# A change to a kernel

A Trainium2 kernel in raw Bass. Each change is traced through the code before it is run; then its result is given, and at the end why.

## The inputs

From the reference program:

~~~python
D_MODEL = 1024
BATCH = 1
SEQ = 256
DEPTH = 2
N_META = 16
D_CONV = 512
CONV_A_WIDTH = 3
DN_HEADS = 4
DN_HEAD_DIM = 128
DN_DIM = DN_HEADS * DN_HEAD_DIM
DN_CONV_WIDTH = 4
DN_CHUNK = 64
D_MIX = D_CONV + DN_DIM
IN_DIM = 3 * D_CONV + 4 * DN_DIM + 2 * DN_HEADS
SWA_HEADS = 16
SWA_KV_HEADS = 4
SWA_HEAD_DIM = 64
SWA_WINDOW = 128
SWA_BLOCK = 128
D_FF = 2816
FFN_CONV_WIDTH = 3
EPS = 1e-6
N_EVEN = (DEPTH + 1) // 2
N_ODD = DEPTH // 2
N_HEADS = 16
HEAD_DIM = D_MODEL // N_HEADS
D_FF_2 = 4 * D_MODEL
N_MIXERS = 2
N_A_LAYERS = (DEPTH + 1) // 2
N_B_LAYERS = DEPTH // 2
NUM_BUCKETS = 32
MAX_DISTANCE = 128
MOBA_BLOCK = 256
MOBA_TOPK = 3
MOBA_Q_CHUNK = 64
DSA_Q_LORA = 256
DSA_KV_LORA = 256
IDX_HEADS = 8
IDX_DIM = 64
DSA_TOPK_MAX = 256
DSA_Q_CHUNK = 128
DSA_IN_DIM = DSA_Q_LORA + DSA_KV_LORA + IDX_DIM + IDX_HEADS
NEG = -1e30
_drawn_inputs = setup_inputs
def setup_inputs(seed=0):
    out = dict(first_inputs(seed))
    for name, value in second_inputs(seed + 1).items():
        if name != "x":
            out[name + "_2"] = value
    return out
def setup_inputs(seed=0):
    import zlib
    import numpy as np
    out = dict(_drawn_inputs(seed))
    spreads = {}
    factors = {'swa_q_norm_w': 5.555,
     'swa_k_norm_w': 5.458,
     'swa_sinks': 8.0,
     'dsa_g_q_2': 3.002,
     'dsa_g_kv_2': 4.969}
    for name, (base, spread) in spreads.items():
        noise = np.random.default_rng([zlib.crc32(name.encode()), seed]).standard_normal(out[name].shape)
        drawn = base * np.exp(spread * noise) if base else spread * noise
        out[name] = __import__('jax').numpy.asarray(drawn.astype(out[name].dtype))
    for name, factor in factors.items():
        out[name] = (out[name] * factor).astype(out[name].dtype)
    return out
~~~

## The kernel

This version passes the check below. Parts that the changes do not touch are left out, as marked.

~~~python
from contextlib import ExitStack
import numpy as np
import concourse.bass as bass
from concourse import mybir
F32 = mybir.dt.float32
F32R = mybir.dt.float32r
ALU = mybir.AluOpType
ACT = mybir.ActivationFunctionType
AX_X = mybir.AxisListType.X
P = 128
D = 1024
KD = D // P
META = 16
SEQ = 256
T = META + SEQ
DFF = 2816
DFF2 = 4096
GATES = DFF // P
# ... lines 19 to 22 left out
HEADS = 16
# ... lines 24 to 27 left out
LINEARS = (
    ("mix_in", 29, KD, 1, 1), ("mix_out", 8, KD, 1, 1),
    ("up0", 2 * GATES, KD, 1, 1), ("down0", 8, GATES, 2, 1),
    ("swa_in", 12, KD, 1, 1), ("swa_out", 8, KD, 1, 1),
    ("up1", 2 * GATES, KD, 1, 1), ("down1", 8, GATES, 2, 1),
    ("moba_in", 24, KD, 1, 1), ("moba_out", 8, KD, 1, 1),
    ("mlp_up0", DFF2 // P, KD, 1, 1), ("mlp_down0", 8, DFF2 // P, 4, 1),
    ("dsa_in", 6, KD, 1, 1), ("dsa_q", 12, 2, 1, 4), ("dsa_kv", 16, 2, 1, 4),
    ("dsa_out", 8, KD, 1, 1),
    ("mlp_up1", DFF2 // P, KD, 1, 1), ("mlp_down1", 8, DFF2 // P, 4, 1),
# ... lines 38 to 41 left out
SLOT = GATES // 2 * P
PARAMS = (("attn_w", 16), ("ffn_w", 16), ("conv_a", 12), ("dn_conv", 48), ("dn_norm", 1),
          ("q_norm", 1), ("k_norm", 1), ("sinks", 16), ("ffn_conv", 2 * 3 * GATES),
          ("ln_attn", 16), ("ln_mlp", 16), ("g_q", 2), ("g_kv", 2), ("final", 8),
          ("a_log", 1), ("dt_bias", 1), ("rel", HEADS))
VLEN = 3 * P
CONSTS = (("ident", P), ("ones", P), ("levels", 7 * P), ("strict", P), ("incl", P),
          ("head64", 40), ("head128", 15), ("onehot", VLEN), ("swa1", T), ("swa0", META + P),
          ("meta", META), ("causal", 2 * P), ("future", VLEN))
# ... lines 51 to 75 left out
def build(nc, x_t, weights, params_d, consts_d, rel_scratch, out_t):
    ctx = ExitStack()
    with ctx:
        sems = {}
        def S(name):
            if name not in sems:
                sems[name] = ctx.enter_context(nc.semaphore(name))
            return sems[name]
# ... lines 84 to 101 left out
        h = sb("h", [P, KD, T])
        x_hi = sb("x_hi", [P, KD, T], F32R)
        x_lo = sb("x_lo", [P, KD, T], F32R)
        y_hi = sb("y_hi", [P, KD, T], F32R)
        y_lo = sb("y_lo", [P, KD, T], F32R)
# ... lines 107 to 119 left out
        relv = sb("relv", [HEADS, VLEN])
        u_at = top[0]
        u_end = words
        a_hi, at = place(u_at, "a_hi", [P, GATES, T], F32R)
        a_lo, _ = place(at, "a_lo", [P, GATES, T], F32R)
        m_hi, at = place(u_at, "m_hi", [P, DFF2 // P, SEQ], F32R)
        m_lo, _ = place(at, "m_lo", [P, DFF2 // P, SEQ], F32R)
        def U(specs, at):
            out = []
            for name, shape in specs:
                t, at = place(at, name, shape)
                out.append(t)
            assert at <= u_end, (specs[-1][0], at, u_end)
            return out
# ... lines 134 to 138 left out
        def prm_col(name, j=0, n=P):
            a = PARAM_AT[name][0] + j
            return prm[0:n, a:a + 1] if isinstance(a, int) else prm[0:n, bass.ds(a, 1)]
        bank = [ctx.enter_context(nc.psum_tensor(f"bank{i}", [P, 512], F32)) for i in range(8)]
        ident = C("ident")
# ... lines 144 to 150 left out
        y_hi_ready, y_lo_ready = S("y_hi_ready"), S("y_lo_ready")
        a_ready, a_hi_ready, a_lo_ready = S("a_ready"), S("a_hi_ready"), S("a_lo_ready")
# ... lines 153 to 159 stand in the diff
        NORMS = {"mix_in": 0, "up0": 1, "swa_in": 2, "up1": 3, "moba_in": 4, "mlp_up0": 5,
                 "dsa_in": 6, "mlp_up1": 7, "final": 8}
        Y0 = {"mix_out": 0, "swa_out": 8, "moba_out": 16, "dsa_q": 24, "dsa_out": 28}
        A0 = {"down0": 0, "down1": GATES, "mlp_down0": 2 * GATES,
              "mlp_down1": 2 * GATES + DFF2 // P}
        PAIR0 = {"up0": 0, "up1": GATES}
        ACT0 = {"up0": 0, "up1": GATES, "mlp_up0": 2 * GATES, "mlp_up1": 2 * GATES + DFF2 // P}
# ... lines 167 to 169 left out
        RESID = {"mix_out": "up0", "down0": "swa_in", "swa_out": "up1", "down1": "moba_in",
# ... lines 171 to 176 left out
        def cols(name, t=0):
            if name == "swa_out" or (name == "up1" and t % 2 == 0):
                return META - LAG, SEQ + LAG
            return (META, SEQ) if name in SECOND or name in ("up1", "down1") else (0, T)
# ... lines 181 to 194 left out
        fin, = U([("fin", [P, KD, SEQ])], u_at)
# ... lines 196 to 246 left out
        def norm_sum(pe, name):
            k = NORMS[name]
            a, n = (META, SEQ) if name in SECOND or name == "final" else (0, T)
# ... lines 250 to 252 left out
        def pe_linear(pe, name, tiles=None):
# ... lines 254 to 264 left out
            begun, chunk = {"swa_out": (2, SWA_EARLY), "moba_out": (3, MOBA_EARLY)}.get(name, (0, 0))
            for t in range(begun):
                pe_tile(pe, lin, t, ready=ready if t == 0 else None, part=(chunk, KD))
            for t in range(begun, min(4, tiles)):
# ... lines 269 to 272 left out
                if name == "mix_in" and t == 3:
                    pe.wait_ge(loaded, 16)
                    nc.tensor.matmul(bank[7][0:HEADS, 0:VLEN],
# ... lines 276 to 289 left out
        def act_std(act, name):
            k = NORMS[name]
            n = SEQ if name in SECOND or name == "final" else T
            act.wait_ge(ms_done, k + 1)
            nc.scalar.activation(std[:, 0:n], bank[4][:, 0:n], ACT.Sqrt, bias=eps[:, 0:1],
                                 scale=1.0 / D).then_inc(std_done, 1)
        def dve_rstd(dve, name):
            k = NORMS[name]
            n = SEQ if name in SECOND or name == "final" else T
            dve.wait_ge(std_done, k + 1)
            nc.vector.reciprocal(rstd[:, 0:n], std[:, 0:n]).then_inc(rstd_done, 1)
# ... lines 301 to 317 left out
        def pool_squares(pool, c):
# ... lines 319 to 323 left out
            if c == KD - 1:
# ... lines 325 to 372 left out
        def gated_slots(eng, name, slot_a, slot_b):
# ... lines 374 to 376 left out
            with eng.Fori(0, (GATES - 4) // 2) as i:
# ... lines 378 to 380 left out
            for j in (GATES - 2, GATES - 1):
                slot_a(j, 0)
                slot_b(j, 0)
        def conv_w(name, tap, j):
            return prm_col("ffn_conv", (0 if name == "up0" else 3 * GATES) + tap * GATES + j)
        def dve_gated(dve, name):
# ... lines 387 to 427 left out
            product(GATES - 1, 0)
            low(GATES - 1, 0)
        def act_gated(act, name):
# ... lines 431 to 456 left out
            silu(GATES - 1, 0)
            high(GATES - 1, 0)
        (qkv, zs, expb, decb, betab, a_t, qk_t, dm, bt, bv, braw, ba, g1, g2, g3, l2s, l2r, colsb,
# ... lines 460 to 467 stand in the diff
        sqb, _ = place(squares_at, "sqb", [P, 8, T])
        kd, _ = place(squares_at + 2 * 3 * 512, "kd", [P, 3, 512])
        oT = place(where[y_hi.name] + 4 * T, "oT", [P, 4, T])[0]
        pb, _ = place(u_at + 12 * T + 3 * 4 * T, "pb", [P, 2, 512])
        state, _ = place(squares_at + 3 * 3 * 512, "state", [P, 2, 4, P])
        xm, _ = place(u_at + 8 * T, "xm", [P, 2, 512])
        xt, _ = place(u_at + 12 * T + 2 * 4 * T, "xt", [P, 2, 512])
# ... lines 475 to 495 left out
        BC = (bank[0], bank[1], bank[2], bank[7])
# ... lines 497 to 516 left out
        def dve_mix(dve, name):
            lin = LIN[name]
            def conv(t, i, *between):
# ... lines 520 to 522 left out
                for (tap, done), other in zip(taps, between):
                    nc.vector.scalar_tensor_tensor(
                        out=cb[:, t % 2, :], in0=g[:, tap:tap + T], scalar=dn_w(tap, t + 4 * i),
                        in1=cb[:, t % 2, :], op0=ALU.mult, op1=ALU.add).then_inc(done, 1)
                    other()
                    if tap:
                        dve.wait_ge(done, t + 1 + 4 * i)
# ... lines 530 to 542 left out
            def plain(t, dst, n=P):
                wait_tile(dve, lin, t)
                nc.vector.tensor_tensor(dst, tile_bank(lin, t)[0:n, 0:T], rstd[0:n, :],
                                        ALU.mult).then_inc(evac_done, 1)
            def side(k):
# ... lines 548 to 556 left out
                if part == 1 and j:
                    y_low(dve, "mix_out", j - 1, av[:, (j - 1) % 2, :])
# ... lines 559 to 569 left out
                if k == SIDES - 1:
                    y_low(dve, "mix_out", 3, av[:, 1, :])
            mix_slots(dve, slot)
            dve.wait_ge(S("rel_done"), 1)
            nc.vector.tensor_tensor(relv[:], bank[7][0:HEADS, 0:VLEN], C("future", HEADS),
                                    ALU.add).then_inc(S("rel_ready"), 1)
            dve_rest(dve, lin.piece0 + BA + AHEAD)
            conv(QKV - 1, 0, nothing, lambda: plain(BA, braw[:, :], 36), nothing)
# ... lines 578 to 580 left out
            dve_link(dve, nc.vector.tensor_scalar(g3[0:4, :], braw[0:4, :], prm_col("dt_bias", 0, 4), 0.0,
                                                  ALU.add, ALU.max))
# ... lines 583 to 589 stand in the diff
                                             ALU.add).then_inc(S("rows_ready"), 1)
            dve_link(dve, nc.vector.tensor_scalar(g1[32:36, :], g1[32:36, :], 1.0, None, ALU.add))
            nc.vector.reciprocal(ba[32:36, :], g1[32:36, :]).then_inc(S("rows_ready"), 1)
# ... lines 593 to 596 left out
                "p (n k) -> p n k", n=2)).then_inc(S("cols_ready"), 1)
            for hd in range(4):
# ... lines 599 to 605 stand in the diff
                if f == 0:
                    dve.wait_ge(S("mix_silu"), QKV)
                nc.vector.scalar_tensor_tensor(
                    out=qkv[:, f, :], in0=qkv[:, f, :], scalar=P ** -0.5 if f < 4 else 1.0,
                    in1=BC[f % 4][:, 0:T], op0=ALU.mult, op1=ALU.mult).then_inc(S("bc_read"), 1)
# ... lines 611 to 625 left out
            for n, (t0, c) in enumerate(CH):
# ... lines 627 to 633 left out
                nc.vector.tensor_tensor(a3, a3, C("strict", c)[:, 0:c].unsqueeze(1).to_broadcast([c, 4, c]),
# ... lines 635 to 639 left out
                nc.vector.tensor_tensor(q3, q3, C("incl", c)[:, 0:c].unsqueeze(1).to_broadcast([c, 4, c]),
                                        ALU.mult).then_inc(S("qk_t_ready"), 1)
            side(7)
            for level, n in INVERSE:
# ... lines 644 to 647 left out
                if level == 1:
                    dve.wait_ge(bt_ready[n], 1)
                    nc.vector.tensor_tensor(by_head(xt_of(n)[0:c, 0:w]),
                                            ident[0:c, 0:c].unsqueeze(1).to_broadcast([c, 4, c]),
                                            by_head(bt[0:c, n, 0:w]), ALU.subtract).then_inc(xt_ready[n], 1)
# ... lines 653 to 665 left out
            for n, (t0, c) in enumerate(CH):
                if n:
                    dve.wait_ge(S("ks_done"), n)
                    for hd in range(4):
                        hs = slice(hd * P, (hd + 1) * P)
                        ins = nc.vector.scalar_tensor_tensor(
                            out=rr[0:c, hs], in0=bank[0][0:c, hs], scalar=negc[0:c, n, hd:hd + 1],
                            in1=bv[0:c, n, hs], op0=ALU.mult, op1=ALU.add)
# ... lines 674 to 694 left out
            nc.vector.reciprocal(l2r[0:4, :], l2s[0:4, :]).then_inc(S("on_ready"), 1)
            side(15)
            dve.wait_ge(S("oz_ready"), 4)
            for hd in range(4):
                dve.wait_ge(S("on_bc"), hd + 1)
                nc.vector.tensor_tensor(zs[:, hd, :], zs[:, hd, :], bank[4 + hd][:, 0:T],
                                        ALU.mult).then_inc(S("y_ready"), 1)
            for hd in range(4):
                y_low(dve, "mix_out", 4 + hd, zs[:, hd, :])
# ... lines 704 to 707 left out
        def act_mix(act, name):
# ... lines 709 to 727 left out
            def side(k):
# ... lines 729 to 734 left out
                elif part == 0 and j:
                    y_high(act, "mix_out", j - 1, av[:, (j - 1) % 2, :], j)
# ... lines 737 to 740 left out
                if k == SIDES - 1:
                    y_high(act, "mix_out", 3, av[:, 1, :], 4)
# ... lines 743 to 750 left out
            act_link(act, nc.scalar.activation(g1[0:4, :], braw[0:4, :], ACT.Abs,
                                               bias=prm_col("dt_bias", 0, 4)))
            act_link(act, nc.scalar.activation(g1[0:4, :], g1[0:4, :], ACT.Exp, scale=-1.0))
            nc.scalar.activation(g1[32:36, :], braw[32:36, :], ACT.Exp, scale=-1.0)
            nc.scalar.activation(small[0:4, 0:1], prm_col("a_log", 0, 4), ACT.Exp)
            nc.scalar.activation(g2[0:4, :], g1[0:4, :], ACT.Ln, bias=1.0).then_inc(S("gates_act"), 1)
# ... lines 757 to 759 left out
            nc.scalar.activation(l2s[:], bank[5][0:8, 0:T], ACT.Sqrt, bias=eps[0:8, 0:1],
                                 scale=1.0).then_inc(S("l2_std"), 1)
            side(4)
            for hd in range(4):
                act.wait_ge(S("bc_done"), hd + 1)
                nc.scalar.activation(decb[:, hd, :], BC[hd][:, 0:T], ACT.Copy).then_inc(
                    S("decb_ready"), 1)
                nc.scalar.activation(expb[:, hd, :], BC[hd][:, 0:T], ACT.Exp).then_inc(
# ... lines 768 to 780 left out
            for i, (x, n) in enumerate(ROWS):
# ... lines 782 to 786 left out
                for hd in range(4):
                    hs = slice(hd * P, (hd + 1) * P)
                    ins = nc.scalar.activation(
                        (bv if x == 8 else kd)[0:c, n, hs], bank[4 - 4 * (i % 2)][0:c, hs], ACT.Copy,
                        scale=colsb[0:c, n, 32 + hd:33 + hd] if x == 8 else kdc[0:c, n, hd:hd + 1])
                ins.then_inc(S("rows_read"), 1)
            for level, n in INVERSE:
# ... lines 794 to 796 left out
                dst = xm_of(n)[0:c, 0:w] if level == 1 else p_of(n)[0:c, 0:w]
                nc.scalar.activation(dst, INV_BANKS[n][0][0:c, 0:w], ACT.Copy).then_inc(p_ready[n], 1)
# ... lines 799 to 809 left out
            nc.scalar.activation(l2s[0:4, :], bank[5][0:4, 0:T], ACT.Sqrt, bias=eps[0:4, 0:1],
                                 scale=1.0 / P).then_inc(S("on_std"), 1)
            side(15)
            for hd in range(4):
                y_high(act, "mix_out", 4 + hd, zs[:, hd, :], 5 + hd)
# ... lines 815 to 817 left out
            act.wait_ge(S("y_ready"), count)
            nc.scalar.activation(y_hi[:, c, a:a + n], y, ACT.Copy).then_inc(y_hi_ready, 1)
# ... lines 820 to 825 stand in the diff
                                        ALU.mult).then_inc(S("sqk_ready"), 1)
            def glu(j):
# ... lines 828 to 834 left out
            for level, n in INVERSE:
# ... lines 836 to 844 left out
                nc.gpsimd.tensor_tensor(by_head(bt[0:c, n, 0:w]), by_head(a_t[0:c, n, 0:w]),
                                        m.unsqueeze(1).to_broadcast([c, 4, c]),
# ... lines 847 to 852 left out
        def pe_mix(pe, name):
# ... lines 854 to 868 left out
            for n, (t0, c) in enumerate(CH):
                tr = nc.tensor.transpose(bank[6][0:c, n * 36:(n + 1) * 36], ba[0:36, t0:t0 + c],
                                         ident[0:36, 0:36])
            tr.then_inc(S("cols_ps"), 1)
            for b in range(16):
# ... lines 874 to 876 left out
                    pe.wait_ge(S("expb_ready"), b - 4 + 1)
                if b >= 8:
# ... lines 879 to 888 stand in the diff
            for n, (t0, c) in enumerate(CH):
                for x, bk in ((4, bank[n]), (0, bank[5 + n])):
# ... lines 891 to 897 left out
            for i, (x, n) in enumerate(ROWS):
# ... lines 899 to 901 left out
                for hd in range(4):
                    tr = nc.tensor.transpose(bank[4 - 4 * (i % 2)][0:c, hd * P:(hd + 1) * P],
                                             qkv[:, x + hd, t0:t0 + c], ident)
# ... lines 905 to 908 left out
            for level in range(1, 8):
                for n in (1, 2, 0):
# ... lines 911 to 914 left out
                    if level == 1:
                        pe.wait_ge(xt_ready[n], 1)
                        for hd in range(4):
                            hs = slice(hd * c, (hd + 1) * c)
                            mm = nc.tensor.transpose(pbank[0:c, hs], xt_of(n)[0:c, hs], ident[0:c, 0:c])
                    else:
# ... lines 921 to 925 left out
                        for hd in range(4):
                            hs = slice(hd * c, (hd + 1) * c)
                            mm = nc.tensor.matmul(pbank[0:c, hs], bt[0:c, n, hs], xm_of(n)[0:c, hs],
# ... lines 929 to 946 left out
            for n, (t0, c) in enumerate(CH):
# ... lines 948 to 955 left out
                for hd in range(4):
                    hs = slice(hd * P, (hd + 1) * P)
                    mm = nc.tensor.matmul(bank[1][0:c, hs], xt_of(n)[0:c, hd * c:(hd + 1) * c],
                                          rr[0:c, hs] if n else bv[0:c, n, hs], start=True, stop=True)
# ... lines 960 to 987 left out
            mm.then_inc(S("on_sum"), 1)
# ... lines 989 to 996 stand in the diff
            rounds = lin.tiles // 4 - 1
# ... lines 998 to 1003 left out
        def dve_store(dve, name, dst):
            lin = LIN[name]
            n = cols(name)[1]
            def slot(t, i):
# ... lines 1008 to 1011 left out
                nc.vector.tensor_tensor(dst[:, t + 4 * i, :], tile_bank(lin, t)[:, 0:n],
# ... lines 1013 to 1048 left out
        def att_pe(pe, at, before=None, tile=None, rows=None):
            s = at.s
            nb, no = len(at.score_banks), len(at.out_banks)
            def turn(u):
# ... lines 1053 to 1057 left out
                for b, dst, keys, c0 in at.turns:
                    tr = nc.tensor.transpose(bank[b][0:keys, dst:dst + P],
                                             at.sm[:, u % 3, c0:c0 + keys], ident)
                tr.then_inc(s["turned"], 1)
            def values(u):
# ... lines 1063 to 1069 left out
                if rows is not None:
# ... lines 1071 to 1098 left out
            for step in range(HEADS + 3):
# ... lines 1100 to 1106 left out
                if rows is not None and step % 2 == 1:
                    values(step - 3)
                    if step < HEADS:
                        rows(step // 2)
# ... lines 1111 to 1120 left out
        def att_dve(dve, at, extra=None, tile=None, after=None):
            s = at.s
            for step in range(HEADS + 5):
# ... lines 1124 to 1141 left out
                if 0 <= u < HEADS:
# ... lines 1143 to 1147 left out
                    nc.vector.reciprocal(at.st[:, u, 8:10], den).then_inc(s["rec"], 1)
# ... lines 1149 to 1160 left out
        def o_cols(at):
            return (0, T) if at.sink else (META, SEQ)
# ... lines 1163 to 1168 left out
        def att_act(act, at, tile=None, rows=None, after=None):
            s = at.s
            a, n = o_cols(at)
            for step in range(HEADS + 4 + (1 if at.sides else 0)):
# ... lines 1173 to 1188 left out
                if rows is not None and u % 2 == 1 and u < HEADS:
                    rows(u // 2)
# ... lines 1191 to 1267 left out
        def pair_reduce(dve, at, p):
            for j in range(2):
# ... lines 1270 to 1272 left out
                if at.extra:
                    nc.vector.tensor_copy(at.slot(u)[:, at.wa:at.c0 + at.wb + 1:at.wb + 1],
                                          prm_col("sinks", u).to_broadcast([P, 2]))
# ... lines 1276 to 1285 left out
        def pair_norm(dve, at, p):
            for j in range(2):
                u = 2 * p + j
                at.wait(dve, "exp", 2 * u + 2)
                nc.vector.reciprocal(at.st[:, u, 6:8], at.st[:, u, 4:6]).then_inc(at.s["rec"], 1)
                at.wait(dve, "rec", u + 1)
                if at.first:
                    nc.vector.tensor_tensor(
                        smx[:, p % 2, :, HD * j:HD * j + META],
                        at.slot(u)[:, 0:2 * at.c0].rearrange("p (x c) -> p x c", x=2)[:, :, 0:META],
                        at.st[:, u, 6:8].unsqueeze(2).to_broadcast([P, 2, META]), ALU.mult)
# ... lines 1297 to 1301 left out
        def pair_low(dve, at, p):
            dve.wait_ge(y_hi_ready, Y0[at.y] + p + 1)
            nc.vector.tensor_tensor(y_lo[:, p, META:T], OUT_BANK[:, 0:SEQ],
# ... lines 1305 to 1318 left out
        def pair_high(act, at, p):
            at.wait(act, "o", p + 1)
            nc.scalar.activation(y_hi[:, p, META:T], OUT_BANK[:, 0:SEQ], ACT.Copy).then_inc(y_hi_ready, 1)
# ... lines 1322 to 1324 left out
        (qs, sqr, vrow, sm_s, pt_s, ptx, st_s, ks4, kr4, smm, ptm, mst, vmbd, kbd, msv, rqv, msm, rqm,
         halves, sel4, smx) = U([
# ... lines 1327 to 1330 left out
            ("msm", [META, HEADS]), ("rqm", [META, HEADS]), ("halves", [P, HEADS]), ("sel4", [4, 2 * P]), ("smx", [P, 2, 2, P])], u_at)
        swa = Pairs(
            "swa", "swa_out", T, W0, META, 1,
# ... lines 1334 to 1346 left out
        def dve_swa(dve, name):
# ... lines 1348 to 1357 left out
            nc.vector.tensor_copy(sel4[:].rearrange("p (a b) -> p a b", b=HD),
                                  ident[0:4, 0:4].unsqueeze(2).to_broadcast([4, 4, HD]))
# ... lines 1360 to 1364 left out
            nc.vector.reciprocal(kr4[:], ks4[:]).then_inc(S("swa_dve"), 1)
# ... lines 1366 to 1381 left out
            def meta_scores():
                dve.wait_ge(S("meta_pe"), 1)
                dve.wait_ge(S("rq_ready"), HEADS)
                dve_link(dve, nc.vector.tensor_tensor(
                    heads, META_IN[0:META, 0:256].rearrange("p (u k) -> p u k", k=META),
                    rqm[:].unsqueeze(2).to_broadcast([META, HEADS, META]), ALU.mult))
                dve_link(dve, nc.vector.tensor_tensor(
                    heads, heads, C("meta", META).unsqueeze(1).to_broadcast([META, HEADS, META]), ALU.add))
# ... lines 1390 to 1393 left out
                nc.vector.tensor_tensor(heads, heads, mst[:, 0, :].unsqueeze(2).to_broadcast([META, HEADS, META]),
                                        ALU.subtract).then_inc(S("meta_dve"), 1)
            def meta_norm():
# ... lines 1397 to 1399 left out
                dve_link(dve, nc.vector.reciprocal(mst[:, 3, :], mst[:, 2, :]))
                nc.vector.tensor_tensor(heads, heads, mst[:, 3, :].unsqueeze(2).to_broadcast([META, HEADS, META]),
# ... lines 1402 to 1424 left out
        def act_swa(act, name):
# ... lines 1426 to 1451 left out
            for p in range(SWA_STEPS):
# ... lines 1453 to 1457 left out
                if p < HEADS // 2:
                    if p < 6:
                        act_round(act, lin.piece0 + 6 + p + AHEAD)
# ... lines 1461 to 1466 stand in the diff
                    nc.scalar.activation(heads_of(smm), heads_of(smm), ACT.Exp).then_inc(S("meta_act"), 1)
# ... lines 1468 to 1505 left out
        def pe_swa(pe, name):
# ... lines 1507 to 1520 left out
            def extra_turn(p):
# ... lines 1522 to 1524 left out
                for dst, x in ((0, 1), (P, 0)):
                    tr = nc.tensor.transpose(bank[7][:, 2 * P + dst:2 * P + dst + P], smx[:, p % 2, x, :], ident)
# ... lines 1527 to 1544 left out
            for c in range(2):
                for f in range(2):
                    tr = nc.tensor.transpose(bank[6][:, 256 * c + P * f:256 * c + P * (f + 1)],
                                             qs[:, 10 + f, META + P * c:META + P * (c + 1)], ident)
            tr.then_inc(S("swa_pe"), 1)
            pe.wait_ge(S("swa_act"), 1)
            for f in range(2):
                for j in range(2):
                    mm = nc.tensor.matmul(bank[5][HD * j:HD * j + META, P * f + HD * j:P * f + HD * (j + 1)],
                                          qs[:, 10 + f, 0:META], ident[:, HD * j:HD * (j + 1)],
# ... lines 1555 to 1559 left out
            out = LIN["swa_out"]
            def early(c):
                pe.wait_ge(y_lo_ready, Y0["swa_out"] + c + 1)
            for p in range(SWA_STEPS):
# ... lines 1564 to 1585 left out
                if p == 7:
                    pe.wait_ge(S("meta_dve"), 3)
                    for t in range(HEADS // 2):
                        tr = nc.tensor.transpose(META_OUT[:, META * t:META * (t + 1)],
                                                 smm[:, t, :, :].rearrange("p j c -> p (j c)"),
                                                 ident[0:META, 0:META])
# ... lines 1592 to 1594 left out
                        mm = nc.tensor.matmul(META_OUT[:, P + 4 * META * f:P + 4 * META * (f + 1)], vmbd[:, f, :],
                                              ptm[:, 4 * META * f:4 * META * (f + 1)], start=True, stop=True)
# ... lines 1597 to 1605 stand in the diff
            "moba", "moba_out", 2 * P, P, 0, 0,
            lambda p, r, g: qm[r, p, P * g:P * (g + 1)],
            lambda p, r, g: qm[r, 8 + p, 0:P * (g + 1)],
# ... lines 1609 to 1618 stand in the diff
                    f = 4 * (b % 2) + j
                    tr = nc.tensor.transpose(bank[4 + b][:, j * P:(j + 1) * P],
                                             src[:, first + f, P * (b // 2):P * (b // 2 + 1)], ident)
                tr.then_inc(S(sem), 1)
        def act_value_rows(act, dst, sem, ready):
            for b in range(4):
                act.wait_ge(S(sem), b + 1)
                nc.scalar.activation(dst[:, b // 2, 512 * (b % 2):512 * (b % 2 + 1)], bank[4 + b][:],
                                     ACT.Copy).then_inc(S(ready), 1)
        def dve_moba(dve, name):
            lin = LIN[name]
            def tile(t):
                wait_tile(dve, lin, t)
                dst, n = qm[:, 8 * (t % 3) + t // 3, :], SEQ
                if t % 3 == 0:
                    nc.vector.scalar_tensor_tensor(out=dst, in0=tile_bank(lin, t)[:, 0:n],
                                                   scalar=HD ** -0.5, in1=rstd[:, 0:n], op0=ALU.mult,
                                                   op1=ALU.mult).then_inc(evac_done, 1)
                else:
                    nc.vector.tensor_tensor(dst, tile_bank(lin, t)[:, 0:n], rstd[:, 0:n],
# ... lines 1639 to 1645 left out
            dve.wait_ge(S("bias_loaded"), 16)
            for p in range(HEADS // 2):
# ... lines 1648 to 1655 left out
                if more:
                    rest(t)
                    tile(t + 1)
                    rest(t + 1)
                    rest(t + 2)
# ... lines 1661 to 1668 stand in the diff
            round_(0)
            act_std(act, name)
            round_(1)
            round_(2)
            for p in range(HEADS // 2):
# ... lines 1674 to 1678 left out
                nc.scalar.activation(vrow_m[:, :, p * P:(p + 1) * P],
                                     bank[7][:, 0:SEQ].rearrange("p (c k) -> p c k", c=2),
# ... lines 1681 to 1689 left out
        def pe_moba(pe, name):
            lin = LIN[name]
            out = LIN["moba_out"]
            def value_turn(p):
# ... lines 1694 to 1696 left out
                for c in range(2):
                    tr = nc.tensor.transpose(bank[7][:, c * P:(c + 1) * P],
                                             qm[:, 16 + p, c * P:(c + 1) * P], ident)
# ... lines 1700 to 1730 left out
        def dve_mlp(dve, name):
            lin = LIN[name]
            def low(t, i):
                dve.wait_ge(a_hi_ready, ACT0[name] + t + 1 + 4 * i)
                nc.vector.tensor_tensor(m_lo[:, t + 4 * i, :], av[:, t % 2, 0:SEQ],
                                        m_hi[:, t + 4 * i, :].bitcast(F32),
                                        ALU.subtract).then_inc(a_lo_ready, 1)
            def slot(t, i):
# ... lines 1739 to 1742 left out
                nc.vector.scalar_tensor_tensor(out=vr[:, t % 2, 0:SEQ], in0=tile_bank(lin, t)[:, 0:SEQ],
                                               scalar=0.0, in1=rstd[:, 0:SEQ], op0=ALU.max,
# ... lines 1745 to 1749 left out
        def act_mlp(act, name):
# ... lines 1751 to 1757 left out
            def squares(t, i):
                act.wait_ge(evac_done, lin.tile0 + t + 1 + 4 * i)
                nc.scalar.activation(av[:, t % 2, 0:SEQ], vr[:, t % 2, 0:SEQ],
                                     ACT.Square).then_inc(S("mlp_sq"), 1)
                nc.scalar.activation(m_hi[:, t + 4 * i, :], vr[:, t % 2, 0:SEQ],
# ... lines 1763 to 1765 left out
        (ds_, qq, kv, vrow_d, bias_d, sm_d, pt_d, st_d, b2) = U([
            ("ds_", [P, 6, SEQ]), ("qq", [P, 12, SEQ]), ("kv", [P, 16, SEQ]), ("vrow_d", [P, 2, D]),
            ("bias_d", [P, HEADS, 2 * P]), ("sm_d", [P, 3, 3 * P]), ("pt_d", [P, 2, 3 * P]),
            ("st_d", [P, HEADS, 10]), ("b2", [P, 2, 3 * P])], u_at)
        sqd, _ = place(u_at + 18 * SEQ, "sqd", [P, 4, SEQ])
        hs2, after = place(u_at + 18 * SEQ + 4 * SEQ, "hs2", [2, SEQ])
        hr2, _ = place(after, "hr2", [2, SEQ])
        rl, _ = place(u_at + 34 * SEQ + 2 * D + HEADS * 2 * P, "rl", [P, 2, 3 * P])
# ... lines 1774 to 1784 left out
        def dve_dsa(dve, name):
# ... lines 1786 to 1788 left out
            nc.vector.reciprocal(hr2[:], hs2[:]).then_inc(S("c_rec"), 1)
            dve.wait_ge(evac_done, lin.tile0 + 6)
            for f in range(4):
                dve.wait_ge(S("c_bc"), f // 2 + 1)
                nc.vector.scalar_tensor_tensor(
                    out=ds_[:, f, :], in0=ds_[:, f, :], scalar=prm_col("g_q" if f < 2 else "g_kv", f % 2),
                    in1=bank[5 + f // 2][:, 0:SEQ], op0=ALU.mult, op1=ALU.mult).then_inc(S("c_ready"), 1)
# ... lines 1796 to 1800 left out
            for t in range(12):
# ... lines 1802 to 1804 left out
                nc.vector.tensor_scalar(qq[:, t, :], tile_bank(q, t)[:, 0:SEQ],
# ... lines 1806 to 1839 left out
            def bias_ready(dve, u):
                dve.wait_ge(S("b2_ready"), 2 * u + 2)
# ... lines 1842 to 1849 stand in the diff
            for f in range(4):
                act.wait_ge(S("c_ready"), f + 1)
                nc.scalar.activation(y_hi[:, f, META:T], ds_[:, f, :], ACT.Copy).then_inc(y_hi_ready, 1)
# ... lines 1853 to 1858 stand in the diff
                    act.wait_ge(S("score_done"), 2 * hd - 2)
                nc.scalar.activation(rl[:, hd % 2, :], bank[4 + hd % 4][:, 0:3 * P],
# ... lines 1861 to 1863 left out
            for t in range(16):
# ... lines 1865 to 1867 left out
                nc.scalar.activation(kv[:, t, :], tile_bank(kvl, t)[:, 0:SEQ], ACT.Copy).then_inc(evac_done, 1)
            act_value_rows(act, vrow_d, "dv_turned", "dv_ready")
            att_act(act, dsa)
        def pool_dsa(pool, name):
            lin = LIN[name]
            for f in range(4):
                pool.wait_ge(evac_done, lin.tile0 + f + 1)
# ... lines 1875 to 1882 stand in the diff
                                        ALU.add).then_inc(S("b2_ready"), 1)
                nc.gpsimd.tensor_tensor(b2[:, u % 2, 2 * P:3 * P], bias_d[:, u, P:2 * P],
                                        pick[:, 2 * P:3 * P], ALU.add).then_inc(S("b2_ready"), 1)
        def pe_dsa(pe, name):
            pe_linear(pe, name, 5)
            for f in range(4):
                pe.wait_ge(S("sqd_ready"), f + 1)
                g = f // 2
                mm = nc.tensor.matmul(bank[4][0:2, 0:SEQ], C("head128")[:, 7 - g:9 - g], sqd[:, f, :],
# ... lines 1892 to 1895 left out
            for g in range(2):
                nc.tensor.matmul(bank[5 + g][:, 0:SEQ], ident[0:2, g:g + 1].to_broadcast([2, P]), hr2[:],
                                 start=True, stop=True).then_inc(S("c_bc"), 1)
            pe.wait_ge(evac_done, LIN[name].tile0 + 6)
            for g in range(2):
                tr = nc.tensor.transpose(bank[4][:, 8 * g:8 * (g + 1)], ds_[0:8, 5, P * g:P * (g + 1)],
                                         ident[0:8, 0:8])
# ... lines 1903 to 1922 left out
        def dve_final(dve):
            dve_rstd(dve, "final")
            for c in range(KD):
                nc.vector.scalar_tensor_tensor(out=fin[:, c, :], in0=h[:, c, META:T],
                                               scalar=prm_col("final", c), in1=rstd[:, 0:SEQ],
# ... lines 1928 to 1949 left out
        def _(sp):
            def load(lin, g, i=0):
                slot, turn = at_piece(g, i, RING)
                if g >= RING:
                    sp.wait_ge(lo_ready, g - RING + 1 + i * RING)
# ... lines 1955 to 1961 stand in the diff
                lin = LIN[name]
                g = lin.piece0
                if lin is LIN["mix_in"]:
# ... lines 1965 to 1971 stand in the diff
                    load(lin, g + 3)
# ... lines 1973 to 1983 left out
            for c in range(KD):
                sp.wait_ge(S("final_ready"), c + 1)
                sp.dma_start(out_t[c], fin[:, c, :]).then_inc(out_done, 16)
            sp.wait_ge(out_done, 16 * KD)
        @block.scalar
        def _(act):
            act.dma_start(prm[:], params_d).then_inc(S("prm_loaded"), 16)
# ... lines 1991 to 1997 stand in the diff
            for c in range(KD):
                nc.scalar.activation(sqb[:, c, :], h[:, c, :], ACT.Square).then_inc(S("x_squared"), 1)
# ... lines 2000 to 2003 left out
        def _(dve):
            nc.vector.memset(eps[:], EPS).then_inc(eps_set, 1)
            nc.vector.memset(gb[:], 0.0).then_inc(eps_set, 1)
# ... lines 2007 to 2013 stand in the diff
            dve.wait_ge(S("x_squared"), KD)
# ... lines 2015 to 2036 left out
def constants():
# ... lines 2038 to 2042 left out
    put("ident", (i == j).astype(np.float32))
# ... lines 2044 to 2054 left out
    dist = 2 * P - 1 - np.arange(VLEN)
    hot = (rel_bucket(np.maximum(dist, 0))[None, :] == np.arange(BUCKETS)[:, None]) & (dist >= 0)[None, :]
    put("onehot", hot.astype(np.float32))
    put("future", np.broadcast_to(np.where(dist < 0, NEG, 0.0)[None, :], (HEADS, VLEN)))
# ... lines 2059 to 2079 left out
def lay_out(a):
# ... lines 2081 to 2084 left out
    rates = np.zeros((D, P), np.float32)
# ... lines 2086 to 2091 left out
    mats = {"mix_in": np.concatenate(parts, 1), "mix_out": a["mix_w_out"][0]}
    for n in range(2):
        up = a["ffn_w_up"][n].reshape(D, 2, GATES, P).transpose(0, 2, 1, 3)
        mats[f"up{n}"] = up.reshape(D, 2 * DFF)
# ... lines 2096 to 2098 left out
    wq = a["swa_wq"][0].reshape(D, HEADS, HD)[:, SWA_ORDER].reshape(D, D)
    wk, wv = a["swa_wk"][0], a["swa_wv"][0]
    mats["swa_in"] = np.concatenate([wk, wq[:, :P], wv, wq[:, P:]], 1)
    mats["swa_out"] = a["swa_wo"][0].reshape(HEADS, HD, D)[SWA_ORDER].reshape(D, D)
    qkv_w = a["moba_w_qkv_2"][0].reshape(D, 3, KD, P).transpose(0, 2, 1, 3)
    mats["moba_in"] = qkv_w.reshape(D, 3 * D)
    mats["moba_out"] = a["moba_w_o_2"][0]
    w = a["dsa_w_in_2"][0]
    heads_w = np.zeros((D, P), np.float32)
# ... lines 2108 to 2110 left out
    uk = a["dsa_w_uk_2"][0].transpose(2, 0, 1).reshape(2 * P, D)
    uv = a["dsa_w_uv_2"][0].transpose(1, 0, 2).reshape(2 * P, D)
# ... lines 2113 to 2137 left out
    x_t = np.ascontiguousarray(h0.T).reshape(KD, P, T)
    return x_t, weights, prm
def kernel(**inputs):
# ... lines 2141 to 2148 left out
    rel = nc.dram_tensor("rel_scratch", (HEADS, P, VLEN), F32, kind="Internal").ap()
    out = nc.dram_tensor("out", (KD, P, SEQ), F32, kind="ExternalOutput").ap()
    build(nc, ap["x_t"], {k: ap[f"w_{k}"] for k in weights}, ap["prm"], ap["cst"], rel, out)
    r = run_bass_kernel_spmd(nc, [arrays], core_ids=[0])
    return r.results[0]["out"].reshape(D, SEQ).T[None]
~~~

## The check

Each version is built for the chip and then run in the instruction-level simulator with its race detector on. The run must end, and the outputs must be finite and agree with the reference within bounds. A version can fail by a data race, a semaphore race, a deadlock, NaN or inf, wrong values, a read of memory that it has not written, or a refusal by the build. The simulator fills memory that was never written with NaN and refuses most reads of bytes that still belong to an earlier tile.

## Change 1, to the kernel above

~~~diff
--- before.py
+++ after.py
@@ -153,7 +153,7 @@
         acc_done, ms_done, std_done, rstd_done = (S("acc_done"), S("ms_done"), S("std_done"),
                                                   S("rstd_done"))
         loaded = S("loaded")
-        h_loaded = [S(f"h_loaded{i}") for i in range(KD // 2)]
+        part_loaded = [S(f"part_loaded{i}") for i in range(KD // 2)]
         eps_set = S("eps_set")
         dve_own, act_own, pool_own = S("dve_own"), S("act_own"), S("pool_own")
         out_done = S("out_done")
@@ -460,8 +460,8 @@
          ecol, negc, dlast, kdc, glast) = U([
             ("qkv", [P, 12, T]), ("zs", [P, 4, T]), ("expb", [P, 4, T]), ("decb", [P, 4, T]),
             ("betab", [P, 4, T]), ("a_t", [P, 3, 512]), ("qk_t", [P, 3, 512]), ("dm", [P, 3, 512]),
-            ("bt", [P, 3, 512]), ("bv", [P, 3, 512]), ("braw", [36, T]), ("ba", [36, T]),
-            ("g1", [36, T]), ("g2", [36, T]), ("g3", [36, T]), ("l2s", [8, T]), ("l2r", [8, T]),
+            ("bt", [P, 3, 512]), ("bv", [P, 3, 512]), ("braw", [36, T]), ("ba", [P, T]),
+            ("g1", [36, T]), ("g2", [36, T]), ("g3", [36, T]), ("l2s", [8, T]), ("l2r", [P, T]),
             ("colsb", [P, 3, 36]), ("ecol", [P, 3, 4]), ("negc", [P, 3, 4]), ("dlast", [P, 3, 4]),
             ("kdc", [P, 3, 4]), ("glast", [P, 3, 4])], u_at)
         squares_at = u_at + 12 * T + 4 * 4 * T
@@ -583,7 +583,7 @@
             dve_link(dve, nc.vector.tensor_tensor(g3[0:4, :], g3[0:4, :], g2[0:4, :], ALU.add))
             dve_link(dve, nc.vector.tensor_scalar(g3[0:4, :], g3[0:4, :], small[0:4, 0:1], -1.0,
                                                   ALU.mult, ALU.mult))
-            dve.wait_ge(S("cleared"), 2)
+            dve.wait_ge(S("cleared"), 3)
             for t0, c in CH:
                 nc.vector.tensor_tensor_scan(ba[0:4, t0:t0 + c], C("ones", 4)[:, 0:1].to_broadcast([4, c]),
                                              g3[0:4, t0:t0 + c], 0.0, ALU.mult,
@@ -599,7 +599,7 @@
                 dve.wait_ge(S("bc_done"), 4 + hd + 1)
                 nc.vector.tensor_copy(betab[:, hd, :], BC[hd][:, 0:T]).then_inc(S("bc_read"), 1)
             dve.wait_ge(S("l2_std"), 1)
-            nc.vector.reciprocal(l2r[:], l2s[:]).then_inc(S("l2_ready"), 1)
+            nc.vector.reciprocal(l2r[0:8, :], l2s[:]).then_inc(S("l2_ready"), 1)
             side(5)
             for f in range(8):
                 dve.wait_ge(S("bc_done"), 8 + f + 1)
@@ -820,6 +820,7 @@
         def pool_mix(pool, name):
             nc.gpsimd.memset(ba[:], 0.0).then_inc(S("cleared"), 1)
             nc.gpsimd.memset(colsb[:], 0.0).then_inc(S("cleared"), 1)
+            nc.gpsimd.memset(l2r[:], 0.0).then_inc(S("cleared"), 1)
             for f in range(8):
                 pool.wait_ge(S("mix_silu"), f + 1)
                 nc.gpsimd.tensor_tensor(sqb[:, f, :], qkv[:, f, :], qkv[:, f, :],
@@ -879,10 +880,9 @@
                     pe.wait_ge(S("bc_read"), b - 8 + 1)
                     if b == 8:
                         pe.wait_ge(S("l2_ready"), 1)
-                rows = 36 if b < 8 else 8
                 col = (b, 32 + b - 4, b - 8)[min(b // 4, 2)]
-                nc.tensor.matmul(BC[b % 4][:, 0:T], ident[0:rows, col:col + 1].to_broadcast([rows, P]),
-                                 (ba if b < 8 else l2r)[0:rows, :], start=True,
+                nc.tensor.matmul(BC[b % 4][:, 0:T], ident[:, col:col + 1].to_broadcast([P, P]),
+                                 (ba if b < 8 else l2r)[:], start=True,
                                  stop=True).then_inc(S("bc_done"), 1)
             side(6)
             pe.wait_ge(S("bc_read"), 12)
@@ -989,8 +989,8 @@
             side(15)
             pe.wait_ge(S("on_ready"), 1)
             for hd in range(4):
-                nc.tensor.matmul(bank[4 + hd][:, 0:T], ident[0:4, hd:hd + 1].to_broadcast([4, P]),
-                                 l2r[0:4, :], start=True, stop=True).then_inc(S("on_bc"), 1)
+                nc.tensor.matmul(bank[4 + hd][:, 0:T], ident[:, hd:hd + 1].to_broadcast([P, P]),
+                                 l2r[:], start=True, stop=True).then_inc(S("on_bc"), 1)
         def store_rounds(eng, lin, slot):
             for t in range(4):
                 slot(t, 0)
@@ -1461,6 +1461,9 @@
                     pair_exps(act, swa, p)
                     if p + 1 < HEADS // 2:
                         squares_mean(p + 1)
+                    else:
+                        act.wait_ge(S("rel_stored"), 16)
+                        load_bias(act, bias_m, 0, HEADS, S("bias_loaded"))
                 if p == 7:
                     act.wait_ge(S("meta_dve"), 2)
                     nc.scalar.activation(mst[:, 1, :], mst[:, 1, :], ACT.Exp).then_inc(S("meta_act"), 1)
@@ -1597,9 +1600,10 @@
                     mm.then_inc(S("meta_pe"), 1)
             pe.wait_ge(swa.s["max"], swa.before["max"] + 2 * HEADS)
             pe_tile(pe, out, 1, part=(0, SWA_EARLY))
-        qm, vrow_m, bias_m, sm_m, pt_m, st_m = U([
-            ("qm", [P, 24, SEQ]), ("vrow_m", [P, 2, D]), ("bias_m", [P, HEADS, 2 * P]),
-            ("sm_m", [P, 4, 3 * P]), ("pt_m", [P, 2, 2, 3 * P]), ("st_m", [P, HEADS, 8])], u_at)
+        qm, vrow_m, sm_m, pt_m, st_m = U([
+            ("qm", [P, 24, SEQ]), ("vrow_m", [P, 2, D]), ("sm_m", [P, 4, 3 * P]),
+            ("pt_m", [P, 2, 2, 3 * P]), ("st_m", [P, HEADS, 8])], u_at)
+        bias_m, = U([("bias_m", [P, HEADS, 2 * P])], u_at + 2 * GATES * T)
         CAUSAL_TURNS = ((4, 0, P, 2 * P), (4, P, P, 0), (4, 2 * P, P, P))
         MOBA_EARLY = 7
         moba = Pairs(
@@ -1609,10 +1613,10 @@
             lambda p, j, chunk: vrow_m[:, chunk, (2 * p + j) * HD:(2 * p + j + 1) * HD],
             lambda u: bias_m[:, u, :], lambda u: bias_m[:, u, P:2 * P], lambda u, x: 1.0,
             (sm_m, pt_m, st_m))
-        def load_bias(act, dst):
-            act.dma_start(dst[:], bass.AP(rel_scratch.tensor, P - 1,
-                                          [[VLEN - 1, P], [P * VLEN, HEADS], [1, 2 * P]])
-                          ).then_inc(S("bias_loaded"), 16)
+        def load_bias(act, dst, u0, n, done):
+            act.dma_start(dst[:, u0:u0 + n, :], bass.AP(rel_scratch.tensor, P - 1 + u0 * P * VLEN,
+                                                        [[VLEN - 1, P], [P * VLEN, n], [1, 2 * P]])
+                          ).then_inc(done, 16)
         def value_rows(pe, src, first, sem):
             for b in range(4):
                 for j in range(4):
@@ -1661,8 +1665,6 @@
                     tile(t + 2)
             pair_low(dve, moba, HEADS // 2 - 1)
         def act_moba(act, name):
-            act.wait_ge(S("rel_stored"), 16)
-            load_bias(act, bias_m)
             lin = LIN[name]
             def round_(t):
                 act_round(act, lin.piece0 + t + AHEAD)
@@ -1842,8 +1844,8 @@
             att_dve(dve, dsa, extra=bias_ready)
         def act_dsa(act, name):
             lin = LIN[name]
-            load_bias(act, bias_d)
             act_store(act, name)
+            load_bias(act, bias_d, 0, HEADS // 4, part_loaded[0])
             act.wait_ge(S("c_sum"), 1)
             nc.scalar.activation(hs2[:], bank[4][0:2, 0:SEQ], ACT.Sqrt, bias=eps[0:2, 0:1],
                                  scale=1.0 / (2 * P)).then_inc(S("c_std"), 1)
@@ -1853,6 +1855,7 @@
             q = LIN["dsa_q"]
             for j in range(q.pieces):
                 act_round(act, q.piece0 + j + AHEAD)
+                load_bias(act, bias_d, (j + 1) * HEADS // 4, HEADS // 4, part_loaded[j + 1])
             for hd in range(8):
                 act.wait_ge(S("idx_done"), hd + 1)
                 if hd >= 2:
@@ -1875,8 +1878,8 @@
                 nc.gpsimd.tensor_tensor(sqd[:, f, :], ds_[:, f, :], ds_[:, f, :],
                                         ALU.mult).then_inc(S("sqd_ready"), 1)
             pool.wait_ge(S("pick_ready"), 1)
-            pool.wait_ge(S("bias_loaded"), 32)
             for u in range(HEADS):
+                pool.wait_ge(part_loaded[u // (HEADS // 4)], 32)
                 if u >= 2:
                     dsa.wait(pool, "max", 2 * (u - 2) + 2)
                 nc.gpsimd.tensor_tensor(b2[:, u % 2, 0:2 * P], bias_d[:, u, :], pick[:, 0:2 * P],
@@ -1955,7 +1958,7 @@
                 sp.dma_start(raw[:, slot, 0:lin.width],
                              weights[lin.name][g - lin.piece0 + i * RING]).then_inc(landed[slot], 16)
             for name in ORDER:
-                if name == "mix_out":
+                if name == "swa_out":
                     sp.wait_ge(S("rel_ready"), 1)
                     sp.dma_start(rel_scratch, relv[:].unsqueeze(1).to_broadcast([HEADS, P, VLEN])
                                  ).then_inc(S("rel_stored"), 16)
@@ -1965,7 +1968,7 @@
                     load(lin, g)
                     for c in range(0, KD, 2):
                         sp.dma_start(h[:, c:c + 2, :], x_t[c:c + 2].rearrange("c p t -> p c t")
-                                     ).then_inc(h_loaded[c // 2], 16)
+                                     ).then_inc(part_loaded[c // 2], 16)
                     load(lin, g + 1)
                     load(lin, g + 2)
                     sp.dma_start(cst[:, 0:2 * P], consts_d[:, 0:2 * P]).then_inc(S("ones_loaded"), 16)
@@ -1991,7 +1994,7 @@
             act_round(act, 0)
             act.wait_ge(S("prm_loaded"), 16)
             for c in range(KD):
-                act.wait_ge(h_loaded[c // 2], 16)
+                act.wait_ge(part_loaded[c // 2], 16)
                 act_x_hi(act, "mix_in", c)
             for g in range(1, AHEAD):
                 act_round(act, g)
@@ -2007,7 +2010,7 @@
             dve_rest(dve, 0)
             dve.wait_ge(S("prm_loaded"), 16)
             for c in range(KD):
-                dve.wait_ge(h_loaded[c // 2], 16)
+                dve.wait_ge(part_loaded[c // 2], 16)
                 dve_x_lo(dve, "mix_in", c)
             for g in range(1, AHEAD):
                 dve_rest(dve, g)
~~~

### Trace

1. Hunks in order.
 - `h_loaded` becomes `part_loaded`, four semaphores.
 - `ba` and `l2r` grow to P partitions.
 - The DVE `cleared` wait goes from 2 to 3; the reciprocal now writes `l2r[0:8]`; Pool gains a memset of `l2r`.
 - PE broadcast matmuls into `BC` and banks 4 to 7 contract over 128 rows.
 - Act loads `bias_m` in the SWA phase at p = 7; `bias_m` moves to `u_at + 2*GATES*T`, and the other moba tiles close up.
 - `load_bias` takes a head range and a semaphore; `act_moba` loses its wait and load.
 - `bias_d` comes in four parts: one after `act_store`, three in the `dsa_q` rounds. Pool waits `part_loaded[u // 4]` at 32.
 - SP stores `rel_scratch` before `swa_out` rather than `mix_out`.
 - The SP, Act and DVE uses of `h_loaded` are renamed.

2. Does any row of the widened operands hold NaN? `ba[:]` is zeroed on 128 rows; DVE then writes rows 0:4 and 32:36. PE reads all rows with `ident[:, col:col+1]`, whose only one is at row `col`: b = 0 gives 0, b = 5 gives 33, b = 7 gives 35. The other rows contribute zero times a finite number. For b = 8 to 15, `l2r` rows 8 to 127 are zero and rows 0:8 are reciprocals of a square root with eps in it. Later `l2r[0:4]` is rewritten and rows 4:8 keep old finite values under zeros of `ident[:, hd]`. The values stand.

3. Can the Pool memset of `l2r` land after DVE's reciprocal, or race PE? Pool issues three memsets with one increment each; DVE waits `cleared` at 3 before the scans into `ba`, well before `nc.vector.reciprocal(l2r[0:8, :], l2s[:])`. The third increment belongs to the `l2r` memset, and all three must be counted. PE waits `l2_ready` at b == 8, so it inherits the order. For b < 8 PE's visible source of order is `rows_ready`, which DVE raises after the same wait; PE's own wait line is left out. The old matmul already read memset rows 4 to 31 of `ba`, so the same wait serves the new rows.

4. Is the wider matmul legal? Stationary [128,128] with a zero step, moving [128,272] fp32, and 272 columns lie within one bank, under the 512 stated in the Trainium skill's "PSUM — Partial Sum Buffer". Both operands start at partition 0. The free sizes of `ba` and `l2r` do not change, so later offsets stay. Overlays: `squares_at` = u_at+28T; `sqb`, `kd` and `state` end at squares_at+4608+1024 = 5632 words, while `braw` starts at +7680. `xm`, `xt` and `pb` lie below 28T. None reaches `ba` or `l2r`.

5. Does `relv` survive to the later store? It is a separate `sb` tile allocated before `u_at = top[0]`, and the one printed write is before `rel_ready`. SP still waits `rel_ready`, raised in mix.

6. Can Act at p = 7 wait `rel_stored` for ever? SP must get to the head of `swa_out`. Act runs `act_round(act, lin.piece0 + 6 + p + AHEAD)` for p = 0 to 5; at p = 5 that is piece0+11+AHEAD, and `swa_in` has pieces 0 to 11. With AHEAD at least 1 (the start loop `range(1, AHEAD)` shows a lookahead), that round consumes a `swa_out` piece which SP issues after the store. So SP has issued the store already, and it depends on nothing from Act's step 7. No cycle.

7. Where does `bias_m` lie, in words? 2*22*272 = 11968; size 16*256 = 4096; end 16064. The dsa set totals 1536+3072+4096+2048+4096+1152+768+160+768 = 17696 under the same assert, so 16064 fits. `a_hi` and `a_lo` occupy exactly 0 to 11968, so `up1` and `down1` leave the loaded bias alone. Moba's rest: 6144+2048+1536+1536+128 = 11392, below 11968.

8. Do live SWA tiles reach past 11968 when the load lands? `qs` is 12*272 = 3264, `smx` 512, `sel4` 256, `halves` 16; most other shapes are left out. The total cannot be formed. This stays the open risk.

9. Older users of 11968 to 16064 are mix's `dm`, `bt`, `bv`, `braw` and `ba`. Their readers finish before `mix_out` gives the residual that feeds `up0` and `swa_in`, whose outputs Act consumes before p = 7. Ordered.

10. Moved moba tiles `sm_m`, `pt_m`, `st_m` now overlie `a_lo`. Their first writes follow moba scores, which follow `moba_in` and hence the whole of `down1`. Later `m_lo` at 8192 to 16384 covers `bias_m`, `sm_m` and `pt_m`, as it covered the old `sm_m` and `pt_m`; its writer, DVE, first needs the norm of moba's output. Closed by that data chain.

11. `bias_loaded`: the one remaining printed increment is 16, and `dve.wait_ge(S("bias_loaded"), 16)` remains in `dve_moba`; the wait for 32 is gone. The removed `rel_stored` wait is replaced at p = 7, before both bias loads.

12. Parts of `bias_d`: `dsa_q` has 12 tiles at four a piece, so j = 0, 1, 2 give u0 = (j+1)*16//4 = 4, 8, 12 on semaphores 1, 2, 3; part 0 comes before. If that were more than 3 pieces, the index would fail; the LINEARS row (12 tiles, last field 4) supports 3. Each semaphore goes 16 from the `h` load, then 32. Can the 32 be met by mixed increments? The Act and DVE waits at 16 precede everything in dsa, so the first DMA has fully landed. The Trainium skill's "DMA: Bandwidth & Descriptors" warns of two DMAs in flight on one semaphore; here they are never both in flight. Pool: u = 0 uses part 0, u = 7 part 1, u = 15 part 3.

13. Source bounds for u0 = 12: last head 15, in-head offset 127+127*383+255 = 49023, below 128*384 = 49152. The destination slices hold 4 heads. The `bias_d` area was `m_lo`; Act reaches the load after `act_store`, later than before, when `mlp_down0` is complete. `sqd`, `hs2` and `rl` do not overlap 10752 to 14848.

14. Weighing: no printed line leads to a fault. The riskiest new access is the Act DMA into `bias_m` during SWA; `act.wait_ge(S("rel_stored"), 16)` closes its source and the offset 11968 its later neighbours, while the SWA extent is unseen. If that failed, a race or a read of foreign bytes would come first. The forecast is a pass.

Verdict before the run: it passes the check (chance of passing: 82 in 100).

### Result

The version passed the check. It also gave the right result on a Trainium2 chip.

## Why change 1 passed

A near version failed with a semaphore race:

~~~text
SemaphoreRace: Pool (I-13792) waits for semaphore $206 bias_loaded >= 32, which can be met by Activation (I-2419) (incremented it to 32) and also by Activation (I-2441) (incremented it to 80): on hardware the wait may pass after either.
~~~

From that version to this one (the hunks that bear on the fault; 3 others are left out):

~~~diff
--- before.py
+++ after.py
@@ -1614,8 +1614,8 @@
             lambda u: bias_m[:, u, :], lambda u: bias_m[:, u, P:2 * P], lambda u, x: 1.0,
             (sm_m, pt_m, st_m))
-        def load_bias(act, dst, u0, n):
+        def load_bias(act, dst, u0, n, done):
             act.dma_start(dst[:, u0:u0 + n, :], bass.AP(rel_scratch.tensor, P - 1 + u0 * P * VLEN,
                                                         [[VLEN - 1, P], [P * VLEN, n], [1, 2 * P]])
-                          ).then_inc(S("bias_loaded"), 16)
+                          ).then_inc(done, 16)
         def value_rows(pe, src, first, sem):
             for b in range(4):
@@ -1846,5 +1846,5 @@
             lin = LIN[name]
             act_store(act, name)
-            load_bias(act, bias_d, 0, HEADS // 4)
+            load_bias(act, bias_d, 0, HEADS // 4, part_loaded[0])
             act.wait_ge(S("c_sum"), 1)
             nc.scalar.activation(hs2[:], bank[4][0:2, 0:SEQ], ACT.Sqrt, bias=eps[0:2, 0:1],
@@ -1856,5 +1856,5 @@
             for j in range(q.pieces):
                 act_round(act, q.piece0 + j + AHEAD)
-                load_bias(act, bias_d, (j + 1) * HEADS // 4, HEADS // 4)
+                load_bias(act, bias_d, (j + 1) * HEADS // 4, HEADS // 4, part_loaded[j + 1])
             for hd in range(8):
                 act.wait_ge(S("idx_done"), hd + 1)
@@ -1880,5 +1880,5 @@
             pool.wait_ge(S("pick_ready"), 1)
             for u in range(HEADS):
-                pool.wait_ge(S("bias_loaded"), 32 + 16 * (u // (HEADS // 4)))
+                pool.wait_ge(part_loaded[u // (HEADS // 4)], 32)
                 if u >= 2:
                     dsa.wait(pool, "max", 2 * (u - 2) + 2)
@@ -1969,5 +1969,5 @@
                     for c in range(0, KD, 2):
                         sp.dma_start(h[:, c:c + 2, :], x_t[c:c + 2].rearrange("c p t -> p c t")
-                                     ).then_inc(h_loaded[c // 2], 16)
+                                     ).then_inc(part_loaded[c // 2], 16)
                     load(lin, g + 1)
                     load(lin, g + 2)
@@ -1995,5 +1995,5 @@
             act.wait_ge(S("prm_loaded"), 16)
             for c in range(KD):
-                act.wait_ge(h_loaded[c // 2], 16)
+                act.wait_ge(part_loaded[c // 2], 16)
                 act_x_hi(act, "mix_in", c)
             for g in range(1, AHEAD):
~~~

The place most easily broken is the four-part load of `bias_d`. `load_bias(act, bias_d, (j + 1) * HEADS // 4, HEADS // 4, part_loaded[j + 1])` gives each part its own semaphore. Pool waits `part_loaded[u // (HEADS // 4)]` at 32: 16 from the `h` load, whose wait Act passed at start-up before issuing any part, and 16 from that part. At most one increment is outstanding on each, so 32 can only mean that this part landed.

The near version sent all parts to `bias_loaded`. After 16 from `bias_m`, the parts bring it to 32, 48, 64 and 80, and no printed line waits for one part's increment before the next part is issued. The message names the wait `>= 32` and two Activation increments, to 32 and to 80; by the counts these are likely part 0 and the last part. Increments of later DMAs could fill the count while part 0 still lacked some, so Pool could read unlanded bytes of `bias_d`.

The message gives the checker's rule. The Trainium skill's "DMA: Bandwidth & Descriptors" gives the cause: up to 16 engines finish independently, so DMAs in flight together that are waited for separately need a semaphore each. In the kernel before the change, `bias_d` was one DMA and Pool waited for 32, after DVE's wait at 16 for `bias_m`; only one load was in flight.

The trace in hindsight. Step 12 decided it: three `dsa_q` rounds, one semaphore per part, the `h` increment complete beforehand.

Step 9 is false in "Older users of 11968 to 16064 are mix's `dm`, `bt`, `bv`, `braw` and `ba`". `g1` occupies 15840 to 16112, `kd` 10688 to 12224 and `state` 12224 to 13248, so these overlap too. They are also mix tiles, so the ordering argument covers them.

Step 8 left the SWA extent open because shapes are left out; the pass settles it for the checker, and the chip run gave the right result. Step 6 rests on the unprinted `act_round`, step 12 on the unprinted `pieces`, step 13 on the unprinted `act_store`.

To carry over. When one DMA is split into parts waited for separately, check that each semaphore has at most one part in flight, and that any earlier increments on a reused semaphore that have a wait of their own were waited for before the part is issued.
